# Hybrid layer: stick-breaking attention, gated convolution and gated feed-forward, prompt plus samples

A Trainium2 kernel in Tile, and a series of changes to it. Each change is traced through the code, then its result is given.

The kernel runs one layer over 512 prompt and 64 sample columns: eight attention heads, eight convolution groups, an output projection and a gated feed-forward. TensorE keeps program order through `tc.manual_schedule`. Each `product` calls `pipe.tick()` once per k step, and the `Pipeline` heap resumes generators such as `attend`, `values` and `keys_cached` at their due tick, so their matmuls fall between projection matmuls. Most operands are split into a high and a low F32R part, and each k step of a `product` takes three matmuls. Tile orders the engines and hands out slots: most tags of `t1` have one, `misc` in PSUM has two, and the weight tags have two each.

## The inputs

The reference program's inputs, by name, type and shape:

~~~text
x_prompt: float32 [1, 512, 2048]
x_sample: float32 [1, 64, 2048]
cache_k: float32 [1, 1, 512, 8, 128]
cache_v: float32 [1, 1, 512, 8, 128]
state_conv: float32 [1, 1, 2, 1024]
g_norm1: float32 [1, 2048]
w_in: float32 [1, 2048, 6144]
g_q: float32 [1, 128]
g_k: float32 [1, 128]
conv_w: float32 [1, 3, 1024]
g_attn_out: float32 [1, 1024]
g_conv_out: float32 [1, 1024]
w_out: float32 [1, 2048, 2048]
g_norm2: float32 [1, 2048]
w_gate: float32 [1, 2048, 5632]
w_up: float32 [1, 2048, 5632]
w_down: float32 [1, 5632, 2048]
~~~

## The kernel

This version passes the check below.

~~~python
import heapq
import math
from contextlib import ExitStack
import concourse.bass as bass
import concourse.tile as tile
from concourse import mybir
from concourse.masks import make_identity
from concourse._compat import with_exitstack
F32 = mybir.dt.float32
F32R = mybir.dt.float32r
AF = mybir.ActivationFunctionType
ALU = mybir.AluOpType
PSUM = bass.MemoryType.PSUM
P = 128
TP = 512
TS = 64
T = TP + TS
HALF = T // 2
HALVES = ((0, HALF), (HALF, T))
D = 2048
KD = D // P
NH = 8
AW = NH * P
NG = 8
CW = NG * P
FF = 5632
NFF = FF // P
CH = 4
EPS = 1e-6
NEG = -1.0e30
QB = TP // P
class Pipeline:
    def __init__(self):
        self.now, self.seq, self.heap = 0, 0, []
    def spawn(self, gen, delay=0):
        self.seq += 1
        heapq.heappush(self.heap, (self.now + delay, self.seq, gen))
    def run_due(self):
        while self.heap and self.heap[0][0] <= self.now:
            gen = heapq.heappop(self.heap)[2]
            try:
                self.spawn(gen, next(gen))
            except StopIteration:
                pass
    def tick(self):
        self.now += 1
        self.run_due()
    def flush(self):
        while self.heap:
            self.now = max(self.now, self.heap[0][0])
            self.run_due()
@with_exitstack
def tile_hybrid_stream_step(
    ctx: ExitStack,
    tc: tile.TileContext,
    x_prompt, x_sample, cache_k, cache_v, state_conv, g_norm1, w_in, g_q, g_k, conv_w,
    g_attn_out, g_conv_out, w_out, g_norm2, w_gate, w_up, w_down,
    y_prompt, y_sample, k_prompt, v_prompt, conv_prompt, k_sample, v_sample, conv_sample,
):
    nc = tc.nc
    mm = nc.tensor.matmul
    xp, xs = x_prompt[0], x_sample[0]
    ck, cv = cache_k[0, 0], cache_v[0, 0]
    w_in, w_out, w_gate, w_up, w_down = w_in[0], w_out[0], w_gate[0], w_up[0], w_down[0]
    yp, ys = y_prompt[0], y_sample[0]
    kp, vp, ks, vs = k_prompt[0, 0], v_prompt[0, 0], k_sample[0, 0], v_sample[0, 0]
    ctx.enter_context(tc.manual_schedule(engines={mybir.EngineType.PE}))
    nc.scalar.preload_act_table_set("natural_log_exp_and_others")
    const = ctx.enter_context(tc.tile_pool(name="const", bufs=1, side="left"))
    wpool = ctx.enter_context(tc.tile_pool(name="wpool", bufs=2, side="left"))
    rpool = ctx.enter_context(tc.tile_pool(name="rpool", bufs=1, side="left"))
    tmp = ctx.enter_context(tc.tile_pool(name="tmp", bufs=2, side="left"))
    xt_dram = tc.dram_tile([KD, P, T], F32, name="xt_dram")
    ps_pj = ctx.enter_context(tc.tile_pool(name="ps_pj", bufs=3, space=PSUM))
    specs = []
    def col_chunk(w, col):
        specs.append((w[:, col : col + P].rearrange("(k p) c -> p k c", p=P), KD, P))
    for h in range(NH):
        for j in range(3):
            col_chunk(w_in, j * AW + h * P)
    for g in range(NG):
        for j in (1, 2, 0):
            col_chunk(w_in, 3 * AW + j * CW + g * P)
    for half in range(2):
        for c in range(D // 256):
            specs.append((w_out[half * AW : (half + 1) * AW, c * 256 : (c + 1) * 256]
                          .rearrange("(k p) c -> p k c", p=P), NH, 256))
    def down_specs(c):
        for d in range(D // 512):
            specs.append((w_down[c * CH * P : (c + 1) * CH * P, d * 512 : (d + 1) * 512]
                          .rearrange("(k p) c -> p k c", p=P), CH, 512))
    NCHK = NFF // CH
    ff_order = []
    for c in range(NCHK):
        for j in range(CH):
            ff_order.append(("gu", c * CH + j))
            if j == 0 and c > 0:
                ff_order.append(("down", c - 1))
    ff_order.append(("down", NCHK - 1))
    for kind, i in ff_order:
        if kind == "gu":
            col_chunk(w_gate, i * P)
            col_chunk(w_up, i * P)
        else:
            down_specs(i)
    ready = []
    def weight_raw(i):
        src, nk, ncol = specs[i]
        raw = wpool.tile([P, 2048], F32, tag="raw", name=f"raw{i}")
        return raw, raw.rearrange("p (k c) -> p k c", k=nk), src
    def weight_split(i):
        nk = specs[i][1]
        hi = wpool.tile([P, 2048], F32R, tag="whi", name=f"whi{i}")
        lo = wpool.tile([P, 2048], F32R, tag="wlo", name=f"wlo{i}")
        ready.append((hi.rearrange("p (k c) -> p k c", k=nk), lo.rearrange("p (k c) -> p k c", k=nk)))
        return hi, lo
    def weight_parts(raw, hi, lo, a, b, lo_eng):
        nc.scalar.copy(out=hi[:, a:b], in_=raw[:, a:b])
        lo_eng.tensor_tensor(out=lo[:, a:b], in0=raw[:, a:b], in1=hi[:, a:b].bitcast(F32), op=ALU.subtract)
    def emit_weight(i):
        raw, raw3, src = weight_raw(i)
        hi, lo = weight_split(i)
        nc.sync.dma_start(out=raw3, in_=src)
        for a in (0, 1024):
            weight_parts(raw, hi, lo, a, a + 1024, nc.vector)
    pos = [0]
    def next_weight():
        i = pos[0]
        pos[0] += 1
        while len(ready) < min(i + 2, len(specs)):
            emit_weight(len(ready))
        out = ready[i]
        ready[i] = None
        return out
    pipe = Pipeline()
    def step(ps, whi, wlo, csl, xhi, xlo, k, nk, a, b):
        for n, (w_, x_) in enumerate(((whi, xhi), (wlo, xhi), (whi, xlo))):
            mm(ps, w_[:, k, csl], x_[:, k, a:b], start=(k == 0 and n == 0), stop=(k == nk - 1 and n == 2))
    def product(ps, whi, wlo, csl, xhi, xlo, nk, a, b):
        for k in range(nk):
            step(ps, whi, wlo, csl, xhi, xlo, k, nk, a, b)
            pipe.tick()
    def split(hi, lo, src, lo_eng=None):
        nc.scalar.copy(out=hi, in_=src)
        (lo_eng or nc.vector).tensor_tensor(out=lo, in0=src, in1=hi.bitcast(F32), op=ALU.subtract)
    ident = const.tile([P, P], F32, name="ident")
    make_identity(nc, ident)
    onef = const.tile([P, P], F32, name="onef")
    nc.vector.memset(onef, 1.0)
    oner = const.tile([P, P], F32R, name="oner")
    nc.vector.tensor_copy(oner, onef)
    neg1r = const.tile([P, P], F32R, name="neg1r")
    nc.vector.tensor_scalar(out=neg1r, in0=onef, scalar1=-1.0, scalar2=None, op0=ALU.mult)
    neg1f = const.tile([P, P], F32, name="neg1f")
    nc.vector.memset(neg1f, -1.0)
    trif = const.tile([P, P], F32, name="trif")
    nc.gpsimd.affine_select(out=trif, in_=neg1f, compare_op=ALU.is_ge, fill=0.0, base=0,
                            pattern=[[-1, P]], channel_multiplier=1)
    trir = const.tile([P, P], F32R, name="trir")
    nc.vector.tensor_copy(trir, trif)
    m01 = const.tile([P, P], F32, name="m01")
    nc.gpsimd.affine_select(out=m01, in_=onef, compare_op=ALU.is_ge, fill=0.0, base=-1,
                            pattern=[[1, P]], channel_multiplier=-1)
    mneg = const.tile([P, P], F32, name="mneg")
    nc.vector.tensor_scalar(out=mneg, in0=m01, scalar1=-NEG, scalar2=NEG, op0=ALU.mult, op1=ALU.add)
    s01 = const.tile([P, TS], F32, name="s01")
    nc.gpsimd.affine_select(out=s01, in_=onef[:, :TS], compare_op=ALU.is_ge, fill=0.0, base=TS - 1,
                            pattern=[[1, TS]], channel_multiplier=-1)
    nc.gpsimd.memset(s01[:TS, :], 0.0)
    sneg = const.tile([P, TS], F32, name="sneg")
    nc.vector.tensor_scalar(out=sneg, in0=s01, scalar1=-NEG, scalar2=NEG, op0=ALU.mult, op1=ALU.add)
    ps_z = tc.alloc_tile_pool(name="ps_z", bufs=1, space=PSUM)
    def misc(name):
        return ps_z.tile([P, 512], F32, tag="misc", name=name, bufs=2)
    rows = {}
    def load_vectors():
        r0 = 0
        for name, ap, n in (("gq", g_q[0], 1), ("gk", g_k[0], 1),
                            ("ga", g_attn_out[0], NH), ("gc", g_conv_out[0], NG),
                            ("cw", conv_w[0].rearrange("w d -> (w d)"), 3 * NG),
                            ("st", state_conv[0, 0].rearrange("w d -> (w d)"), 2 * NG), ("g2", g_norm2[0], KD)):
            rows[name] = r0
            nc.sync.dma_start(out=vraw[r0 : r0 + n, :], in_=ap.rearrange("(r c) -> r c", c=P))
            r0 += n
    g1c = const.tile([P, KD], F32, name="g1c")
    vec = const.tile([P, P], F32, name="vec")
    gqs = const.tile([P, 1], F32, name="gqs")
    def turn_vectors():
        ps = misc("ps_vec")
        nc.tensor.transpose(ps[:, :P], vraw, ident)
        nc.vector.tensor_copy(vec, ps[:, :P])
        nc.vector.tensor_scalar(out=gqs, in0=vec[:, rows["gq"] : rows["gq"] + 1], scalar1=1.0 / math.sqrt(P),
                                scalar2=None, op0=ALU.mult)
    epst = const.tile([P, 5], F32, name="epst")
    nc.vector.memset(epst, EPS)
    nhalf = const.tile([P, 5], F32, name="nhalf")
    nc.vector.memset(nhalf, -0.5)
    def col(name, i=0):
        return vec[:, rows[name] + i : rows[name] + i + 1]
    xpool = tc.alloc_tile_pool(name="xpool", bufs=1, side="right")
    xhi = xpool.tile([P, KD, T], F32R, name="xhi")
    xlo = xpool.tile([P, KD, T], F32R, name="xlo")
    apool = tc.alloc_tile_pool(name="apool", bufs=1, side="left")
    o_attn = apool.tile([P, NH, T], F32, name="o_attn")
    hpool = tc.alloc_tile_pool(name="hpool", bufs=1, side="left")
    vraw = hpool.tile([P, P], F32, name="vraw")
    nc.vector.memset(vraw, 0.0)
    g1raw = hpool.tile([KD, P], F32, name="g1raw")
    R1 = rpool.tile([P, T], F32, tag="R", name="R1", bufs=2)
    XCH = ((0, 1), (1, 2), (2, 4), (4, 6), (6, 8), (8, 12), (12, 16))
    SCH = ((0, 4), (4, 8), (8, 16))
    ssx = rpool.tile([P, 5, len(XCH)], F32, name="ssx")
    nc.vector.memset(ssx, 1.0)
    nc.vector.memset(ssx[:, 4, :], 0.0)
    nc.vector.memset(ssx[TS:, 4, :], 1.0)
    xin, xsn = {}, {}
    def load_x(c):
        k0, k1 = XCH[c]
        xin[c] = hpool.tile([P, 4, (k1 - k0) * P], F32, name=f"xin{c}")
        nc.sync.dma_start(out=xin[c], in_=xp[:, k0 * P : k1 * P].rearrange("(i p) c -> p i c", p=P))
    def load_s(c):
        k0, k1 = SCH[c]
        xsn[c] = hpool.tile([TS, (k1 - k0) * P], F32, name=f"xsn{c}")
        nc.sync.dma_start(out=xsn[c], in_=xs[:, k0 * P : k1 * P])
    def turn_samples(c):
        k0, k1 = SCH[c]
        pss = misc(f"psx_s{c}")
        for k in range(k1 - k0):
            nc.tensor.transpose(pss[:, k * TS : (k + 1) * TS], xsn[c][:, k * P : (k + 1) * P], ident[:TS, :TS])
        return pss
    def turn_x(kt, c, k, sc, pss):
        psx = ps_z.tile([P, 512], F32, tag=f"z{kt % 3}", name=f"psx{kt}")
        for i in range(4):
            nc.tensor.transpose(psx[:, i * P : (i + 1) * P], xin[c][:, i, k * P : (k + 1) * P], ident)
        if kt < NH:
            st = o_attn[:, kt, :]
        elif kt < KD - 1:
            st = hpool.tile([P, T], F32, tag="st", name=f"st{kt}", bufs=7)
        else:
            st = rpool.tile([P, T], F32, tag="R", name=f"st{kt}", bufs=2)
        nc.scalar.copy(out=st[:, :TP], in_=psx)
        ks_ = kt - SCH[sc][0]
        nc.scalar.copy(out=st[:, TP:], in_=pss[:, ks_ * TS : (ks_ + 1) * TS])
        stores.append((kt, st))
        nc.vector.tensor_scalar(out=xhi[:, kt, :], in0=st, scalar1=g1c[:, kt : kt + 1], scalar2=None, op0=ALU.mult)
        nc.vector.scalar_tensor_tensor(out=xlo[:, kt, :], in0=st, scalar=g1c[:, kt : kt + 1],
                                       in1=xhi[:, kt, :].bitcast(F32), op0=ALU.mult, op1=ALU.subtract)
    squares = [(c, i) for c in range(len(XCH)) for i in range(4)] + [(c, 4) for c in range(len(SCH))]
    def square(c, i):
        src = xin[c][:, i, :] if i < 4 else xsn[c]
        r = src.shape[0]
        nc.scalar.activation(out=src, in_=src, func=AF.Square, accum_out=ssx[:r, i, c : c + 1])
    LAG = 3
    stores = []
    with tc.manual_schedule(engines={mybir.EngineType.Activation, mybir.EngineType.DVE, mybir.EngineType.SP}):
        raw, raw3, src = weight_raw(0)
        hi, lo = weight_split(0)
        w0h, w0l = ready[0]
        def load_w0(q):
            nc.sync.dma_start(out=raw3[:, 4 * q : 4 * q + 4, :], in_=src[:, 4 * q : 4 * q + 4, :])
        load_x(0)
        load_s(0)
        nc.sync.dma_start(out=g1raw, in_=g_norm1[0].rearrange("(r c) -> r c", c=P))
        load_x(1)
        load_w0(0)
        load_x(2)
        load_x(3)
        load_s(1)
        load_w0(1)
        load_x(4)
        load_s(2)
        load_x(5)
        load_w0(2)
        load_x(6)
        load_w0(3)
        raw1, raw1v, src1 = weight_raw(1)
        hi1, lo1 = weight_split(1)
        nc.sync.dma_start(out=raw1v, in_=src1)
        q0ps = [ps_pj.tile([P, HALF], F32, tag="pj", name="pj") for _ in HALVES]
        for kt in range(KD + LAG):
            if kt == 14:
                load_vectors()
            if kt == KD - 1:
                raw2, raw2v, src2 = weight_raw(2)
                nc.sync.dma_start(out=raw2v, in_=src2)
                for kt_, st in stores:
                    nc.sync.dma_start(out=xt_dram[kt_], in_=st)
                stores.clear()
            for sc, (k0, k1) in enumerate(SCH):
                if kt == k0:
                    pss, psc = turn_samples(sc), sc
            if kt == 0:
                psg = misc("ps_g1")
                nc.tensor.transpose(psg[:, :KD], g1raw, ident[:KD, :KD])
                nc.vector.tensor_copy(out=g1c, in_=psg[:, :KD])
            for c, (k0, k1) in enumerate(XCH):
                if k0 <= kt < k1:
                    turn_x(kt, c, kt - k0, psc, pss)
            if kt in (0, 4, 8, 12):
                weight_parts(raw, hi, lo, kt * P, (kt + 4) * P, nc.gpsimd)
            if kt in (15, 16):
                weight_parts(raw1, hi1, lo1, (kt - 15) * 1024, (kt - 14) * 1024, nc.gpsimd)
            if kt >= 4 and squares and XCH[squares[0][0]][1] <= kt:
                square(*squares.pop(0))
            if kt >= LAG:
                for ps, (a, b) in zip(q0ps, HALVES):
                    step(ps, w0h, w0l, slice(0, P), xhi, xlo, kt - LAG, KD, a, b)
        pos[0] = 1
        while squares:
            square(*squares.pop(0))
        nc.sync.dma_start(out=xt_dram[KD - 1], in_=stores[0][1])
        turn_vectors()
        ssr = rpool.tile([P, 5], F32, name="ssr")
        nc.vector.reduce_sum(out=ssr, in_=ssx, axis=mybir.AxisListType.X)
        nc.vector.tensor_scalar(out=ssr, in0=ssr, scalar1=1.0 / D, scalar2=EPS, op0=ALU.mult, op1=ALU.add)
        rst = rpool.tile([P, 5], F32, name="rst")
        nc.gpsimd.tensor_tensor(out=rst, in0=ssr, in1=nhalf, op=ALU.pow)
    hi2, lo2 = weight_split(2)
    for a in (0, 1024):
        weight_parts(raw2, hi2, lo2, a, a + 1024, nc.vector)
    def row_scale():
        psr = misc("ps_r1")
        psr2 = misc("ps_r1s")
        for i in range(5):
            n = P if i < 4 else TS
            dst = psr[:, i * P : (i + 1) * P] if i < 4 else psr2[:, :TS]
            mm(dst, onef[:n, :], dg[:n, i, :n], start=True, stop=True)
        nc.vector.tensor_copy(R1[:, :TP], psr)
        nc.vector.tensor_copy(R1[:, TP:], psr2[:, :TS])
    hpool.release()
    def rsqrt_mean(dst, src, n, width):
        ms = tmp.tile([P, HALF], F32, tag="ms", name="ms", bufs=1)[:, :width]
        y = tmp.tile([P, HALF], F32, tag="y", name="y")[:, :width]
        t = tmp.tile([P, HALF], F32, tag="t", name="t", bufs=1)[:, :width]
        nc.vector.tensor_scalar(out=ms, in0=src, scalar1=1.0 / n, scalar2=EPS, op0=ALU.mult, op1=ALU.add)
        nc.scalar.activation(out=y, in_=ms, func=AF.Ln)
        nc.scalar.activation(out=y, in_=y, func=AF.Exp, scale=-0.5)
        nc.vector.tensor_tensor(out=t, in0=y, in1=y, op=ALU.mult)
        nc.vector.scalar_tensor_tensor(out=t, in0=t, scalar=-0.5, in1=ms, op0=ALU.mult, op1=ALU.mult)
        nc.vector.scalar_tensor_tensor(out=dst, in0=t, scalar=1.5, in1=y, op0=ALU.add, op1=ALU.mult)
    def channel_sums(src_hi, src_lo, a, b, name):
        ps = misc(name)[:, : b - a]
        mm(ps, oner, src_hi, start=True, stop=False)
        mm(ps, oner, src_lo, start=False, stop=True)
        return ps
    UW = T + 4
    cpool = tc.alloc_tile_pool(name="cpool", bufs=1, side="left")
    t1 = tc.alloc_tile_pool(name="t1", bufs=1, side="left")
    dg = t1.tile([P, 5, P], F32, tag="vtok", name="dg")
    for i in range(5):
        n = P if i < 4 else TS
        nc.vector.tensor_scalar(out=dg[:n, i, :n], in0=ident[:n, :n], scalar1=rst[:n, i : i + 1], scalar2=None,
                                op0=ALU.mult)
    def project(evac, banks=(None, None), defer=None):
        whi, wlo = next_weight()
        for bank, (a, b) in zip(banks, HALVES):
            if bank:
                ps = ps_z.tile([P, 512], F32, tag=bank, name="pjz")[:, :HALF]
            else:
                ps = ps_pj.tile([P, HALF], F32, tag="pj", name="pj")
            product(ps, whi, wlo, slice(0, P), xhi, xlo, KD, a, b)
            if defer is None:
                evac(ps, a, b)
            else:
                defer.append((evac, ps, a, b))
    lags = [0]
    def norm_evac(name, gcol, dst_f, dst_hi, dst_lo, first, after=None):
        E = t1.tile([P, T], F32, tag="E", name=f"E{name}", bufs=2)
        def rest(a, b, sh, sl):
            if first:
                lags[0] += 3
            yield 12 + lags[0] if first else 13
            ss = channel_sums(sh, sl, a, b, "ss")
            r = tmp.tile([P, HALF], F32, tag="r", name="r")
            rsqrt_mean(r, ss, P, HALF)
            nc.vector.scalar_tensor_tensor(out=dst_f[:, a:b], in0=E[:, a:b], scalar=gcol, in1=r,
                                           op0=ALU.mult, op1=ALU.mult)
            e = min(b, TP)
            split(dst_hi[:, a:e], dst_lo[:, a:e], dst_f[:, a:e])
            if after and b == T:
                pipe.spawn(after)
        def evac(ps, a, b):
            nc.vector.tensor_tensor(out=E[:, a:b], in0=ps, in1=R1[:, a:b], op=ALU.mult)
            sq = tmp.tile([P, HALF], F32, tag="sq", name="sq")
            sh = tmp.tile([P, HALF], F32R, tag="sh", name="sh")
            sl = tmp.tile([P, HALF], F32R, tag="sl", name="sl")
            nc.scalar.activation(out=sq, in_=E[:, a:b], func=AF.Square)
            split(sh, sl, sq)
            pipe.spawn(rest(a, b, sh, sl))
        return evac
    def to_tokens(src, name, dst):
        pa = misc(f"{name}a")
        for i in range(4):
            nc.tensor.transpose(pa[:, i * P : (i + 1) * P], src[:, i * P : (i + 1) * P], ident)
        nc.vector.tensor_copy(out=dst[:, 0:4, :].rearrange("p i c -> p (i c)"), in_=pa)
        yield 8
        pb = misc(f"{name}b")
        nc.tensor.transpose(pb[:, :P], src[:, T - P : T], ident)
        nc.scalar.copy(out=dst[:, 4, :], in_=pb[:, :P])
    def softplus(dst, ps, scratch):
        nc.scalar.activation(out=scratch, in_=ps, func=AF.Abs)
        nc.scalar.activation(out=scratch, in_=scratch, func=AF.Exp, scale=-1.0)
        nc.scalar.activation(out=scratch, in_=scratch, func=AF.Ln, bias=1.0)
        nc.vector.scalar_tensor_tensor(out=dst, in0=ps, scalar=0.0, in1=scratch, op0=ALU.max, op1=ALU.add)
    kw = dict(start=False, skip_group_check=True)
    def attend(h, st):
        qf, qh, ql, kf, kh, kl, kcT, cV = (st[n] for n in ("qf", "qh", "ql", "kf", "kh", "kl", "kcT", "cV"))
        yield 15 + (4 if h == 0 else 0)
        z = [ps_z.tile([P, 512], F32, tag=f"z{i}", name=f"z{i}") for i in range(3)]
        zb = [z[0], z[1][:, :384], z[2][:, :256], z[2][:, 256:384]]
        pr = [t1.tile([P, (T, 384, 384)[i]], F32, tag=f"pr{i}", name=f"pr{i}") for i in range(3)]
        pb = [pr[0][:, :512], pr[1], pr[2][:, :256], pr[2][:, 256:384]]
        ph = [t1.tile([P, (T, 384, 256)[i]], F32R, tag=f"ph{i}", name=f"ph{i}") for i in range(3)]
        pl = [t1.tile([P, (T, 384, 256)[i]], F32R, tag=f"pl{i}", name=f"pl{i}") for i in range(3)]
        width = (512, 384, 256)
        full = (512, 384, 384)
        def scores(i):
            kk, q0 = slice(i * P, (i + 1) * P), i * P
            if i == 3:
                mm(zb[i], kf[:, kk], qf[:, q0:TP], stop=False, **kw)
                return
            for n, (a_, b_) in enumerate(((kh, qh), (kl, qh), (kh, ql))):
                mm(zb[i], a_[:, kk], b_[:, q0:TP], start=(n == 0), stop=False, skip_group_check=True)
        for b in (2, 1, 0):
            parts = (2, 3) if b == 2 else (b,)
            w = full[b]
            for i in parts:
                scores(i)
            softplus(pr[b][:, :w], z[b][:, :w], pr[b][:, :w])
            for i in parts:
                nc.gpsimd.tensor_tensor(out=pb[i][:, :P], in0=pb[i][:, :P], in1=m01, op=ALU.mult)
            split(ph[b][:, : width[b]], pl[b][:, : width[b]], pr[b][:, : width[b]])
            if b == 2:
                nc.gpsimd.tensor_tensor(out=pb[2][:, P:], in0=pb[2][:, P:], in1=pb[3], op=ALU.add)
                s1h = t1.tile([P, 256], F32R, tag="s1h", name="s1h")
                s1l = t1.tile([P, 256], F32R, tag="s1l", name="s1l")
                split(s1h, s1l, pb[2])
            if b == 1:
                nc.gpsimd.tensor_tensor(out=pb[1][:, P:], in0=pb[1][:, P:], in1=pb[2], op=ALU.add)
                s0h = t1.tile([P, 384], F32R, tag="s0h", name="s0h")
                s0l = t1.tile([P, 384], F32R, tag="s0l", name="s0l")
                split(s0h, s0l, pb[1])
        zs = misc("zs")
        for b in (4, 3, 2, 1, 0):
            lk = kf[:, T - P : T] if b == 4 else kcT[:, b * P : (b + 1) * P]
            mm(zs[:, b * TS : b * TS + P], lk, qf[:, T - P : T], start=True, stop=True, skip_group_check=True)
        zc = t1.tile([P, 320], F32, tag="zc", name="zc")
        nc.scalar.copy(out=zc, in_=zs[:, TS : TS + 320])
        yield 2
        ktok = t1.tile([P, 5, P], F32, tag="ktok", name="ktok")
        yield from to_tokens(kf, "kt", ktok)
        nc.sync.dma_start(out=kp[:, h, :].rearrange("(i p) d -> p i d", p=P), in_=ktok[:, 0:4, :])
        nc.sync.dma_start(out=ks[:, h, :], in_=ktok[TS:, 4, :])
        def weights(b):
            for i in ((2, 3) if b == 2 else (b,)):
                nc.vector.scalar_tensor_tensor(out=zb[i][:, :P], in0=zb[i][:, :P], scalar=0.0, in1=mneg,
                                               op0=ALU.min, op1=ALU.add)
            nc.scalar.activation(out=pr[b][:, : full[b]], in_=z[b][:, : full[b]], func=AF.Exp)
            split(ph[b][:, : width[b]], pl[b][:, : width[b]], pr[b][:, : width[b]])
        yield 18
        mm(zb[3], trif, pb[3], stop=False, **kw)
        mm(zb[2][:, P:], neg1f, pb[3], stop=False, **kw)
        mm(zb[2], trir, ph[2], stop=False, **kw)
        mm(zb[2], trir, pl[2], stop=True, **kw)
        weights(2)
        yield 5
        mm(zb[1], trir, ph[1], stop=False, **kw)
        mm(zb[1], trir, pl[1], stop=False, **kw)
        mm(zb[1][:, P:], neg1r, s1h, stop=False, **kw)
        mm(zb[1][:, P:], neg1r, s1l, stop=True, **kw)
        weights(1)
        yield 5
        mm(zb[0], trir, ph[0][:, :TP], stop=False, **kw)
        mm(zb[0], trir, pl[0][:, :TP], stop=False, **kw)
        mm(zb[0][:, P:], neg1r, s0h, stop=False, **kw)
        mm(zb[0][:, P:], neg1r, s0l, stop=True, **kw)
        weights(0)
        yield 16
        vtok, vh, vl = st["vtok"], st["vh"], st["vl"]
        po = misc("po")
        mm(po[:, 384:512], vtok[:, 3, :], pb[3], start=True, stop=False, skip_group_check=True)
        for i in (2, 1, 0):
            for n, (a_, b_) in enumerate(((vh, ph[i]), (vl, ph[i]), (vh, pl[i]))):
                mm(po[:, i * P : 512], a_[:, i, :], b_[:, : 512 - i * P], stop=(i == 0 and n == 2), **kw)
        nc.scalar.copy(out=o_attn[:, h, :TP], in_=po)
        sp = t1.tile([P, T], F32, tag="pr0", name="sp")
        softplus(sp[:, :320], zc, sp[:, :320])
        nc.gpsimd.tensor_tensor(out=sp[:, 256:320], in0=sp[:, 256:320], in1=s01, op=ALU.mult)
        sh = t1.tile([P, T], F32R, tag="ph0", name="sph")
        sl = t1.tile([P, T], F32R, tag="pl0", name="spl")
        sums = sp[:, 320:]
        nc.gpsimd.tensor_copy(sums[:, 192:256], sp[:, 256:320])
        for b in (2, 1, 0):
            nc.gpsimd.tensor_tensor(out=sums[:, b * TS : (b + 1) * TS], in0=sums[:, (b + 1) * TS : (b + 2) * TS],
                                    in1=sp[:, (b + 1) * TS : (b + 2) * TS], op=ALU.add)
        split(sh, sl, sp)
        yield 18
        cz = misc("cz")
        mm(cz[:, :320], trir, sh[:, :320], start=True, stop=False, skip_group_check=True)
        mm(cz[:, :320], trir, sl[:, :320], stop=False, **kw)
        mm(cz[:, :256], neg1r, sh[:, 320:], stop=False, **kw)
        mm(cz[:, :256], neg1r, sl[:, 320:], stop=True, **kw)
        ws = t1.tile([P, 384], F32, tag="pr1", name="ws")
        nc.gpsimd.memset(ws[:, :TS], 0.0)
        nc.vector.tensor_tensor(out=ws[:, TS:], in0=cz[:, :320], in1=zc, op=ALU.add)
        nc.vector.scalar_tensor_tensor(out=ws[:, 320:], in0=ws[:, 320:], scalar=0.0, in1=sneg,
                                       op0=ALU.min, op1=ALU.add)
        nc.scalar.activation(out=ws[:, TS:], in_=ws[:, TS:], func=AF.Exp)
        yield 16
        os_ = misc("os")
        for b in range(5):
            lv = vtok[:, 4, :] if b == 4 else cV[:, b, :]
            mm(os_[:, :P], lv, ws[:, b * TS : b * TS + P], start=(b == 0), stop=(b == 4))
        nc.scalar.copy(out=o_attn[:, h, TP:], in_=os_[:, TS:P])
    def values(h, st, Ev):
        yield 5
        vtok = t1.tile([P, 5, P], F32, tag="vtok", name="vtok")
        yield from to_tokens(Ev, "vt", vtok)
        nc.sync.dma_start(out=vp[:, h, :].rearrange("(i p) d -> p i d", p=P), in_=vtok[:, 0:4, :])
        nc.sync.dma_start(out=vs[:, h, :], in_=vtok[TS:, 4, :])
        vh = t1.tile([P, 3, P], F32R, tag="vh", name="vh")
        vl = t1.tile([P, 3, P], F32R, tag="vl", name="vl")
        split(vh, vl, vtok[:, 0:3, :])
        st.update(vtok=vtok, vh=vh, vl=vl)
    def keys_cached(st, lag):
        yield lag
        kc = misc("kc")
        for i in range(4):
            nc.tensor.transpose(kc[:, i * P : (i + 1) * P], st["cK"][:, i, :], ident)
        st["kcT"] = t1.tile([P, TP], F32, tag="kcT", name="kcT")
        nc.scalar.copy(out=st["kcT"], in_=kc)
    def head(h):
        st = {}
        st["cK"] = t1.tile([P, 4, P], F32, tag="cK", name="cK")
        st["cV"] = t1.tile([P, 4, P], F32, tag="cV", name="cV", bufs=2)
        nc.sync.dma_start(out=st["cK"], in_=ck[:, h, :].rearrange("(i p) d -> p i d", p=P))
        nc.sync.dma_start(out=st["cV"], in_=cv[:, h, :].rearrange("(i p) d -> p i d", p=P))
        for n in ("q", "k"):
            st[n + "f"] = t1.tile([P, T], F32, tag=n + "f", name=n + "f")
            st[n + "h"] = t1.tile([P, TP], F32R, tag=n + "h", name=n + "h")
            st[n + "l"] = t1.tile([P, TP], F32R, tag=n + "l", name=n + "l")
        q_evac = norm_evac("q", gqs, st["qf"], st["qh"], st["ql"], h == 0)
        k_evac = norm_evac("k", col("gk"), st["kf"], st["kh"], st["kl"], h == 0, after=attend(h, st))
        pipe.spawn(keys_cached(st, 20 if h else 52))
        if h == 0:
            waiting = [(q_evac, ps, a, b) for ps, (a, b) in zip(q0ps, HALVES)]
            project(k_evac, (None, "z1"), waiting)
            row_scale()
            for evac, ps, a, b in waiting:
                evac(ps, a, b)
        else:
            project(q_evac)
            project(k_evac)
        Ev = t1.tile([P, T], F32, tag="E", name="Ev", bufs=2)
        def v_evac(ps, a, b):
            nc.vector.tensor_tensor(out=Ev[:, a:b], in0=ps, in1=R1[:, a:b], op=ALU.mult)
        project(v_evac, ("z2", None) if h == 0 else (None, None))
        pipe.spawn(values(h, st, Ev))
    for h in range(NH):
        head(h)
    cstate = rpool.tile([P, 2, 2, NG], F32, name="cstate")
    bt = {}
    def open_b():
        pipe.flush()
        t1.release()
        bt["pool"] = bpool = tc.alloc_tile_pool(name="bpool", bufs=1, side="left")
        bt["oc"] = bpool.tile([P, NG, T], F32, name="o_conv")
        bt["ah"] = bpool.tile([P, NH, T], F32R, name="mixa_hi")
        bt["al"] = bpool.tile([P, NH, T], F32R, name="mixa_lo")
    def make_mix(src, gname, hi, lo, rows_of):
        R = rpool.tile([P, T], F32, tag="R", name=f"R{gname}", bufs=2)
        for a, b in HALVES:
            acc = tmp.tile([P, HALF], F32, tag="acc", name="acc", bufs=1)
            for i in range(8):
                sq = acc if i == 0 else tmp.tile([P, HALF], F32, tag="sq", name="sqg")
                nc.scalar.activation(out=sq, in_=src[:, i, a:b], func=AF.Square)
                if i:
                    nc.gpsimd.tensor_tensor(out=acc, in0=acc, in1=sq, op=ALU.add)
            sh = tmp.tile([P, HALF], F32R, tag="sh", name="shg")
            sl = tmp.tile([P, HALF], F32R, tag="sl", name="slg")
            split(sh, sl, acc)
            yield rows_of
            ss = channel_sums(sh, sl, a, b, "ssg")
            rsqrt_mean(R[:, a:b], ss, 8 * P, HALF)
        for i in range(8):
            for a, b in HALVES:
                m = tmp.tile([P, HALF], F32, tag="r", name="m")
                nc.vector.scalar_tensor_tensor(out=m, in0=src[:, i, a:b], scalar=col(gname, i), in1=R[:, a:b],
                                               op0=ALU.mult, op1=ALU.mult)
                split(hi[:, i, a:b], lo[:, i, a:b], m)
            yield 2
    def conv_group(g):
        gates = []
        def evac_gc(ps, a, b):
            t = tmp.tile([P, HALF], F32, tag="sq", name="gcr")
            nc.vector.tensor_tensor(out=t, in0=ps, in1=R1[:, a:b], op=ALU.mult)
            nc.vector.tensor_tensor(out=t, in0=t, in1=R1[:, a:b], op=ALU.mult)
            gates.append(t)
        project(evac_gc)
        u = cpool.tile([P, UW], F32, tag="u", name="u")
        c = cpool.tile([P, UW - 2], F32, tag="c", name="c")
        nc.gpsimd.memset(u[:, 0:2], 0.0)
        for r in range(2):
            nc.gpsimd.tensor_copy(u[:, TP + 2 + r : TP + 3 + r], col("st", r * NG + g))
        def evac_hc(ps, a, b):
            t = gates[0] if a == 0 else gates[1]
            e = min(b, TP)
            nc.vector.tensor_tensor(out=u[:, a + 2 : e + 2], in0=ps[:, : e - a], in1=t[:, : e - a], op=ALU.mult)
            if b > TP:
                nc.vector.tensor_tensor(out=u[:, TP + 4 :], in0=ps[:, e - a :], in1=t[:, e - a :], op=ALU.mult)
        project(evac_hc)
        nc.gpsimd.tensor_copy(cstate[:, 0, :, g], u[:, TP : TP + 2])
        nc.gpsimd.tensor_copy(cstate[:, 1, :, g], u[:, UW - 2 : UW])
        nc.scalar.activation(out=c, in_=u[:, 0 : UW - 2], func=AF.Copy, scale=col("cw", g))
        for r in (1, 2):
            nc.vector.scalar_tensor_tensor(out=c, in0=u[:, r : UW - 2 + r], scalar=col("cw", r * NG + g), in1=c,
                                           op0=ALU.mult, op1=ALU.add)
        def evac_gb(ps, a, b):
            if not bt:
                open_b()
            o_conv = bt["oc"]
            t = tmp.tile([P, HALF], F32, tag="y", name="gbr")
            nc.vector.tensor_tensor(out=t, in0=ps, in1=R1[:, a:b], op=ALU.mult)
            e = min(b, TP)
            nc.vector.tensor_tensor(out=o_conv[:, g, a:e], in0=t[:, : e - a], in1=c[:, a:e], op=ALU.mult)
            if b > TP:
                nc.vector.tensor_tensor(out=o_conv[:, g, TP:], in0=t[:, e - a :], in1=c[:, TP + 2 :], op=ALU.mult)
        project(evac_gb)
    for g in range(NG):
        conv_group(g)
        if g == 1:
            pipe.spawn(make_mix(o_attn, "ga", bt["ah"], bt["al"], 30))
    pipe.flush()
    def state_out():
        yield 6
        pst = misc("ps_state")
        nc.tensor.transpose(pst[:32, :P], cstate.rearrange("p a r g -> p (a r g)"), ident)
        cst = rpool.tile([32, P], F32, name="cst")
        nc.scalar.copy(out=cst, in_=pst[:32, :P])
        nc.sync.dma_start(out=conv_prompt[0, 0].rearrange("r (g c) -> (r g) c", c=P), in_=cst[:16, :])
        nc.sync.dma_start(out=conv_sample[0, 0].rearrange("r (g c) -> (r g) c", c=P), in_=cst[16:, :])
    xpool.release()
    ypool = tc.alloc_tile_pool(name="ypool", bufs=1, side="right")
    x2 = ypool.tile([P, KD, T], F32, name="x2")
    mpool = tc.alloc_tile_pool(name="mpool", bufs=1, side="right")
    mixc_hi = mpool.tile([P, NG, T], F32R, name="mixc_hi")
    mixc_lo = mpool.tile([P, NG, T], F32R, name="mixc_lo")
    for kt in range(KD):
        nc.sync.dma_start(out=x2[:, kt, :], in_=xt_dram[kt])
    def out_proj(mhi, mlo, after=None):
        for c in range(D // 256):
            whi, wlo = next_weight()
            for j in range(2):
                kt = 2 * c + j
                for a, b in HALVES:
                    ps = ps_pj.tile([P, HALF], F32, tag="pj", name="pjo")
                    product(ps, whi, wlo, slice(j * P, (j + 1) * P), mhi, mlo, 8, a, b)
                    nc.vector.tensor_tensor(out=x2[:, kt, a:b], in0=ps, in1=x2[:, kt, a:b], op=ALU.add)
                if after:
                    after(kt)
    pipe.spawn(state_out())
    pipe.spawn(make_mix(bt["oc"], "gc", mixc_hi, mixc_lo, 40))
    out_proj(bt["ah"], bt["al"])
    pipe.flush()
    bt["pool"].release()
    cpool.release()
    apool.release()
    h2pool = tc.alloc_tile_pool(name="h2pool", bufs=1, side="left")
    h2hi = h2pool.tile([P, KD, T], F32R, name="h2hi")
    h2lo = h2pool.tile([P, KD, T], F32R, name="h2lo")
    acc2 = [h2pool.tile([P, HALF], F32, name=f"acc2_{i}") for i in range(2)]
    def after_b2(kt):
        nc.scalar.activation(out=h2hi[:, kt, :], in_=x2[:, kt, :], func=AF.Copy, scale=col("g2", kt))
        nc.vector.scalar_tensor_tensor(out=h2lo[:, kt, :], in0=x2[:, kt, :], scalar=col("g2", kt),
                                       in1=h2hi[:, kt, :].bitcast(F32), op0=ALU.mult, op1=ALU.subtract)
        for i, (a, b) in enumerate(HALVES):
            if kt == 0:
                nc.scalar.activation(out=acc2[i], in_=x2[:, kt, a:b], func=AF.Square)
            else:
                sq = tmp.tile([P, HALF], F32, tag="sq", name="sq2")
                nc.scalar.activation(out=sq, in_=x2[:, kt, a:b], func=AF.Square)
                nc.gpsimd.tensor_tensor(out=acc2[i], in0=acc2[i], in1=sq, op=ALU.add)
    out_proj(mixc_hi, mixc_lo, after_b2)
    R2 = rpool.tile([P, T], F32, tag="R", name="R2", bufs=2)
    parts2 = []
    for i in range(2):
        sh = tmp.tile([P, HALF], F32R, tag="sh", name="sh2")
        sl = tmp.tile([P, HALF], F32R, tag="sl", name="sl2")
        split(sh, sl, acc2[i])
        parts2.append((sh, sl))
    def row_scale2():
        for i, (a, b) in enumerate(HALVES):
            ss = channel_sums(*parts2[i], a, b, "ss2")
            rsqrt_mean(R2[:, a:b], ss, D, HALF)
    mpool.release()
    fpool = tc.alloc_tile_pool(name="fpool", bufs=1, side="right")
    turn = [0]
    def ps_tile(name):
        turn[0] += 1
        if turn[0] % 2:
            return ps_pj.tile([P, HALF], F32, tag="pj", name=name)
        return ps_z.tile([P, 512], F32, tag=f"z{turn[0] // 2 % 3}", name=name)[:, :HALF]
    hts = {}
    def gate_up(ft):
        hh = fpool.tile([P, T], F32R, tag="hh", name=f"hh{ft}", bufs=6)
        hl = fpool.tile([P, T], F32R, tag="hl", name=f"hl{ft}", bufs=6)
        hts[ft] = (hh, hl)
        ss = []
        def gate_evac(ps, a, b):
            gt = tmp.tile([P, HALF], F32, tag="y", name="gt")
            s = tmp.tile([P, HALF], F32, tag="r", name="s")
            nc.vector.tensor_tensor(out=gt, in0=ps, in1=R2[:, a:b], op=ALU.mult)
            nc.scalar.activation(out=s, in_=gt, func=AF.Silu)
            ss.append(s)
        whi, wlo = next_weight()
        waiting = []
        for a, b in HALVES:
            ps = ps_tile("pg")
            product(ps, whi, wlo, slice(0, P), h2hi, h2lo, KD, a, b)
            waiting.append((ps, a, b))
            if ft == 0 and a == 0:
                continue
            if ft == 0:
                row_scale2()
            for args in waiting:
                gate_evac(*args)
            waiting = []
        whi, wlo = next_weight()
        for i, (a, b) in enumerate(HALVES):
            ps = ps_tile("pu")
            product(ps, whi, wlo, slice(0, P), h2hi, h2lo, KD, a, b)
            ut = tmp.tile([P, HALF], F32, tag="sq", name="ut")
            nc.vector.tensor_tensor(out=ut, in0=ps, in1=R2[:, a:b], op=ALU.mult)
            nc.vector.tensor_tensor(out=ut, in0=ut, in1=ss[i], op=ALU.mult)
            split(hh[:, a:b], hl[:, a:b], ut)
    obs = {}
    def store_y(kt, half):
        c, j = kt // 2, kt % 2
        js = slice(j * P, (j + 1) * P)
        alone = c == KD // 2 - 1
        cs = slice(kt * P, (kt + 1) * P) if alone else slice(c * 256, (c + 1) * 256)
        if half == 0 and j == 0:
            obs["p"] = fpool.tile([P, 4, 256], F32, tag="ob", name="ob", bufs=2)
            obs["s"] = fpool.tile([TS, 256], F32, tag="obs", name="obs", bufs=2)
        ob, os_ = obs["p"], obs["s"]
        yield 5
        po = misc("pot")
        for i in (0, 1):
            nc.tensor.transpose(po[:, i * P : (i + 1) * P], x2[:, kt, (2 * half + i) * P : (2 * half + i + 1) * P], ident)
        if half:
            po2 = misc("pot2")
            nc.tensor.transpose(po2[:TS, :P], x2[:, kt, TP:], ident)
        nc.vector.tensor_copy(out=ob[:, 2 * half : 2 * half + 2, js],
                              in_=po[:, :256].rearrange("p (i c) -> p i c", i=2))
        sel = js if alone else slice(0, 256)
        if alone or j:
            nc.sync.dma_start(out=yp[2 * half * P : (2 * half + 2) * P, cs].rearrange("(i p) c -> p i c", p=P),
                              in_=ob[:, 2 * half : 2 * half + 2, sel])
        if half:
            nc.scalar.copy(out=os_[:, js], in_=po2[:TS, :P])
            if alone or j:
                nc.scalar.dma_start(out=ys[:, cs], in_=os_[:, sel])
    def down(c):
        last = c == NCHK - 1
        for d in range(D // 512):
            whi, wlo = next_weight()
            pss = {}
            def part(j, i, f):
                kt = 4 * d + j
                cs = slice(j * P, (j + 1) * P)
                a, b = HALVES[i]
                if f == 0:
                    pss[j, i] = ps_tile("pd")
                hh, hl = hts[c * CH + f]
                for n, (w_, x_) in enumerate(((whi, hh), (wlo, hh), (whi, hl))):
                    mm(pss[j, i], w_[:, f, cs], x_[:, a:b], start=(f == 0 and n == 0), stop=(f == CH - 1 and n == 2))
                pipe.tick()
                if f == CH - 1:
                    nc.vector.tensor_tensor(out=x2[:, kt, a:b], in0=pss[j, i], in1=x2[:, kt, a:b], op=ALU.add)
                    if last:
                        pipe.spawn(store_y(kt, i))
            if d == 0:
                order = [(j, i, f) for f in range(CH) for j in (0, 1) for i in (0, 1)]
                order += [(j, i, f) for j in (2, 3) for i in (0, 1) for f in range(CH)]
            else:
                order = [(j, i, f) for j in range(4) for i in (0, 1) for f in range(CH)]
            for args in order:
                part(*args)
    for kind, i in ff_order:
        if kind == "gu":
            gate_up(i)
        else:
            down(i)
    pipe.flush()
    ps_z.release()
    fpool.release()
    ypool.release()
    h2pool.release()
_INS = ["x_prompt", "x_sample", "cache_k", "cache_v", "state_conv", "g_norm1", "w_in", "g_q", "g_k", "conv_w",
        "g_attn_out", "g_conv_out", "w_out", "g_norm2", "w_gate", "w_up", "w_down"]
_OUTS = [((1, 512, 2048), "float32"), ((1, 64, 2048), "float32"),
         ((1, 1, 512, 8, 128), "float32"), ((1, 1, 512, 8, 128), "float32"), ((1, 1, 2, 1024), "float32"),
         ((1, 1, 64, 8, 128), "float32"), ((1, 1, 64, 8, 128), "float32"), ((1, 1, 2, 1024), "float32")]
def kernel(**inputs):
    import numpy as _np
    import concourse.bacc as _bacc
    import concourse.tile as _tile
    from concourse import mybir as _mybir
    from concourse.bass_utils import run_bass_kernel_spmd as _run
    nc = _bacc.Bacc("TRN2", target_bir_lowering=False, num_devices=1, dynamic_dma_scratch_size=1024)
    arrays, args = {}, []
    for name in _INS:
        a = _np.ascontiguousarray(inputs[name])
        arrays[f"in_{name}_dram"] = a
        args.append(nc.dram_tensor(f"in_{name}_dram", a.shape, _mybir.dt.from_np(a.dtype), kind="ExternalInput").ap())
    for i, (shape, dtype) in enumerate(_OUTS):
        dt = _mybir.dt.from_np(_np.dtype(dtype))
        args.append(nc.dram_tensor(f"out_{i}_dram", shape, dt, kind="ExternalOutput").ap())
    with _tile.TileContext(nc) as tc:
        tile_hybrid_stream_step(tc, *args)
    r = _run(nc, [arrays], core_ids=[0])
    return tuple(r.results[0][f"out_{i}_dram"] for i in range(len(_OUTS)))
~~~

## The check

Each version is built for the chip and then run in the instruction-level simulator with its race detector on. The run must end, and the outputs must be finite and agree with the reference within bounds. A version can fail by a data race (a PSUM bank conflict among them), a semaphore race, a deadlock, NaN or inf, wrong values, a read of memory that it has not written, or a refusal by the build. The simulator fills memory that was never written with NaN and refuses most reads of bytes that still belong to an earlier tile. Tile gives a tile its slot at its first write; tiles of one tag take their slots in the order in which the code first writes them, while other ready work may be reordered; a deadlock over slots is found when the kernel is built.

## Change 1, to the kernel above

~~~diff
--- before.py
+++ after.py
@@ -368,7 +368,7 @@
         E = t1.tile([P, T], F32, tag="E", name=f"E{name}", bufs=2)
         def rest(a, b, sh, sl):
             if first:
-                lags[0] += 3
+                lags[0] += 5
             yield 12 + lags[0] if first else 13
             ss = channel_sums(sh, sl, a, b, "ss")
             r = tmp.tile([P, HALF], F32, tag="r", name="r")
@@ -405,7 +405,7 @@
     kw = dict(start=False, skip_group_check=True)
     def attend(h, st):
         qf, qh, ql, kf, kh, kl, kcT, cV = (st[n] for n in ("qf", "qh", "ql", "kf", "kh", "kl", "kcT", "cV"))
-        yield 15 + (4 if h == 0 else 0)
+        yield 15 + (10 if h == 0 else 0)
         z = [ps_z.tile([P, 512], F32, tag=f"z{i}", name=f"z{i}") for i in range(3)]
         zb = [z[0], z[1][:, :384], z[2][:, :256], z[2][:, 256:384]]
         pr = [t1.tile([P, (T, 384, 384)[i]], F32, tag=f"pr{i}", name=f"pr{i}") for i in range(3)]
@@ -522,8 +522,8 @@
         vl = t1.tile([P, 3, P], F32R, tag="vl", name="vl")
         split(vh, vl, vtok[:, 0:3, :])
         st.update(vtok=vtok, vh=vh, vl=vl)
-    def keys_cached(st, lag):
-        yield lag
+    def keys_cached(st):
+        yield 20
         kc = misc("kc")
         for i in range(4):
             nc.tensor.transpose(kc[:, i * P : (i + 1) * P], st["cK"][:, i, :], ident)
@@ -541,7 +541,7 @@
             st[n + "l"] = t1.tile([P, TP], F32R, tag=n + "l", name=n + "l")
         q_evac = norm_evac("q", gqs, st["qf"], st["qh"], st["ql"], h == 0)
         k_evac = norm_evac("k", col("gk"), st["kf"], st["kh"], st["kl"], h == 0, after=attend(h, st))
-        pipe.spawn(keys_cached(st, 20 if h else 52))
+        pipe.spawn(keys_cached(st))
         if h == 0:
             waiting = [(q_evac, ps, a, b) for ps, (a, b) in zip(q0ps, HALVES)]
             project(k_evac, (None, "z1"), waiting)
~~~

Head 0's norm lags grow by 5 instead of 3 per half, its `attend` waits 25 ticks instead of 19, and `keys_cached` waits 20 ticks for every head. Two things are to be checked: whether head 0's `ws` is first written under tag `pr1` before head 1's `attend` first writes its `pr1`, and whether head 0's `zs` matmuls can run while head 1's `kc` awaits the `kcT` slot.

Each `project` gives 32 ticks; count them from head 0's k projection. The four `rest` generators start at 33 and the last yields 12 + 20, so `attend` starts at 65 and resumes at 90. Its yields 2, 8, 18, 5, 5, 16 and 18 put `cz` and `ws` at 162. Head 1's last norm resumes at 129 + 13 = 142, its `attend` at 157. Head 1's `pr1` is first written first, and `ws` waits for that single slot.

`kcT` has one slot, filled by head 0 at 21. Head 1's `kc` takes one of two `misc` slots at 85. Head 0's `zs` takes the other at 90 and runs, so this place holds.

At 157 head 1's `zs` takes a `misc` slot; its copy needs the one `zc` slot, which head 0 keeps until the addition into `ws`. At 162 `cz` takes the second, read only by that addition. At 166 head 1's `values` needs a slot for `pa`: zero remain. TensorE keeps program order, so the matmuls at 190 that `weights(1)` needs to release head 1's `pr1` never issue. The circle is closed.

Verdict: it deadlocks.

Result: the version deadlocked.

~~~text
DeadlockException: Deadlock detected!
Tile u_5614 (needed by I-5616, InstMemset from kernel.py::602) is waiting for a slot of tag 'u' (without tag= or offset=, a tile's tag is its name) of pool 'cpool' (bufs=1); all of that tag's slots are held by u_5212.
Tile cV_1505 (needed by I-1507, InstDMACopy from kernel.py::537) is waiting for a slot of tag 'cV' (without tag= or offset=, a tile's tag is its name) of pool 't1' (bufs=2); all of that tag's slots are held by cV_536, cV_847.
Tile cK_2111 (needed by I-2113, InstDMACopy from kernel.py::536) is waiting for a slot of tag 'cK' (without tag= or offset=, a tile's tag is its name) of pool 't1' (bufs=1); all of that tag's slots are held by cK_1504.
[cut]
~~~

## Change 2, to the kernel above

~~~diff
--- before.py
+++ after.py
@@ -522,8 +522,8 @@
         vl = t1.tile([P, 3, P], F32R, tag="vl", name="vl")
         split(vh, vl, vtok[:, 0:3, :])
         st.update(vtok=vtok, vh=vh, vl=vl)
-    def keys_cached(st, lag):
-        yield lag
+    def keys_cached(st):
+        yield 20
         kc = misc("kc")
         for i in range(4):
             nc.tensor.transpose(kc[:, i * P : (i + 1) * P], st["cK"][:, i, :], ident)
@@ -541,7 +541,7 @@
             st[n + "l"] = t1.tile([P, TP], F32R, tag=n + "l", name=n + "l")
         q_evac = norm_evac("q", gqs, st["qf"], st["qh"], st["ql"], h == 0)
         k_evac = norm_evac("k", col("gk"), st["kf"], st["kh"], st["kl"], h == 0, after=attend(h, st))
-        pipe.spawn(keys_cached(st, 20 if h else 52))
+        pipe.spawn(keys_cached(st))
         if h == 0:
             waiting = [(q_evac, ps, a, b) for ps, (a, b) in zip(q0ps, HALVES)]
             project(k_evac, (None, "z1"), waiting)
~~~

The wait in `keys_cached` becomes 20 ticks for every head, so head 0's cached keys are transposed during its k projection instead of its v projection. Two things are to be checked: whether the load of `cK` into space released by `hpool` depends on nothing TensorE issues after the `kc` transposes, and whether the `misc` slot of `kc` is freed without waiting on `row_scale` or later matmuls.

Head 0's `cK` is a tile of `t1`, opened on the left after `hpool.release()`. Its load therefore waits at most for the last accesses of `vraw`, `g1raw`, `xin`, `xsn` and the `st` tiles of `hpool`. On TensorE these are transposes into `ps_g1`, in `turn_x`, `turn_samples` and `turn_vectors`; elsewhere they are the squares, copies, splits and `xt_dram` stores. The opening block holds all of them. The new wait puts `kc` at tick 21 of the k projection, later in TensorE's program order, so the load depends on nothing behind `kc`.

`misc` has two slots, and the one of `ps_vec` returns with the copy into `vec`. `kc` has one reader, `nc.scalar.copy(out=st["kcT"], in_=kc)`. That copy needs the four transposes and the `kcT` slot, which no earlier tile holds, in the same space from `hpool`. It needs no later matmul, so both slots can return for `psr` and `psr2` at tick 32. `attend` starts at 57 and finds `st["kcT"]` set.

Verdict: it passes the check.

Result: the version passed the check.

## Change 3, to the kernel above

~~~diff
--- before.py
+++ after.py
@@ -368,8 +368,8 @@
         E = t1.tile([P, T], F32, tag="E", name=f"E{name}", bufs=2)
         def rest(a, b, sh, sl):
             if first:
-                lags[0] += 3
-            yield 12 + lags[0] if first else 13
+                lags[0] += 5
+            yield 12 + lags[0] if first else 12
             ss = channel_sums(sh, sl, a, b, "ss")
             r = tmp.tile([P, HALF], F32, tag="r", name="r")
             rsqrt_mean(r, ss, P, HALF)
~~~

Head 0's norm lags grow by 5 instead of 3 per half, and the other heads' norms wait 12 ticks instead of 13. Two things are to be checked: whether head 0's `ws` is first written under tag `pr1` before head 1's `attend` first writes its `pr1`, and whether head 0's `os_` gets a `misc` slot while head 1's `values` waits for `vtok`.

Each `project` gives 32 ticks, counted from head 0's k projection. Head 0's last `rest` starts at 33 and yields 32, so `attend` starts at 65 and resumes at 84. Its yields 2, 8, 18, 5, 5, 16 and 18 put `cz` and `ws` at 156, queued at 138. Head 1's last norm starts at 129 and resumes at 141; its `attend` is queued then, also for 156. The heap breaks equal times by `seq`, so head 0 runs first and `ws` is written before head 1's `pr1`. The earlier `pr1` tile was last read by `weights(1)` at 117.

Head 0's `os_` is due at 172. `vtok` has one slot, kept by head 0 until `os_` reads `vtok[:, 4, :]`. At 166 head 1's `attend` places its second `kt` transpose, whose `misc` slot returns with the copy into `ktok`. `values` then puts `pa` in a slot that waits for `vtok`. Its next `misc` tile comes at 174, and head 2's `kc` at 181. The addition into `ws` at 156 frees `zc`, so head 1's `zs` gives its slot back. One of two slots is free at 172, so `os_` runs and releases `vtok` and `ws`.

Verdict: it passes the check.

Result: the version passed the check.

## Change 4, on top of change 2

~~~diff
--- before.py
+++ after.py
@@ -104,22 +104,18 @@
         else:
             down_specs(i)
     ready = []
-    def weight_raw(i):
+    def weight_tiles(i):
         src, nk, ncol = specs[i]
         raw = wpool.tile([P, 2048], F32, tag="raw", name=f"raw{i}")
-        return raw, raw.rearrange("p (k c) -> p k c", k=nk), src
-    def weight_split(i):
-        nk = specs[i][1]
         hi = wpool.tile([P, 2048], F32R, tag="whi", name=f"whi{i}")
         lo = wpool.tile([P, 2048], F32R, tag="wlo", name=f"wlo{i}")
         ready.append((hi.rearrange("p (k c) -> p k c", k=nk), lo.rearrange("p (k c) -> p k c", k=nk)))
-        return hi, lo
+        return raw, hi, lo, raw.rearrange("p (k c) -> p k c", k=nk), src
     def weight_parts(raw, hi, lo, a, b, lo_eng):
         nc.scalar.copy(out=hi[:, a:b], in_=raw[:, a:b])
         lo_eng.tensor_tensor(out=lo[:, a:b], in0=raw[:, a:b], in1=hi[:, a:b].bitcast(F32), op=ALU.subtract)
     def emit_weight(i):
-        raw, raw3, src = weight_raw(i)
-        hi, lo = weight_split(i)
+        raw, hi, lo, raw3, src = weight_tiles(i)
         nc.sync.dma_start(out=raw3, in_=src)
         for a in (0, 1024):
             weight_parts(raw, hi, lo, a, a + 1024, nc.vector)
@@ -253,8 +249,7 @@
     LAG = 3
     stores = []
     with tc.manual_schedule(engines={mybir.EngineType.Activation, mybir.EngineType.DVE, mybir.EngineType.SP}):
-        raw, raw3, src = weight_raw(0)
-        hi, lo = weight_split(0)
+        raw, hi, lo, raw3, src = weight_tiles(0)
         w0h, w0l = ready[0]
         def load_w0(q):
             nc.sync.dma_start(out=raw3[:, 4 * q : 4 * q + 4, :], in_=src[:, 4 * q : 4 * q + 4, :])
@@ -273,16 +268,15 @@
         load_w0(2)
         load_x(6)
         load_w0(3)
-        raw1, raw1v, src1 = weight_raw(1)
-        hi1, lo1 = weight_split(1)
-        nc.sync.dma_start(out=raw1v, in_=src1)
+        w1 = weight_tiles(1)
+        nc.sync.dma_start(out=w1[3], in_=w1[4])
         q0ps = [ps_pj.tile([P, HALF], F32, tag="pj", name="pj") for _ in HALVES]
         for kt in range(KD + LAG):
             if kt == 14:
                 load_vectors()
             if kt == KD - 1:
-                raw2, raw2v, src2 = weight_raw(2)
-                nc.sync.dma_start(out=raw2v, in_=src2)
+                w2 = weight_tiles(2)
+                nc.sync.dma_start(out=w2[3], in_=w2[4])
                 for kt_, st in stores:
                     nc.sync.dma_start(out=xt_dram[kt_], in_=st)
                 stores.clear()
@@ -299,7 +293,7 @@
             if kt in (0, 4, 8, 12):
                 weight_parts(raw, hi, lo, kt * P, (kt + 4) * P, nc.gpsimd)
             if kt in (15, 16):
-                weight_parts(raw1, hi1, lo1, (kt - 15) * 1024, (kt - 14) * 1024, nc.gpsimd)
+                weight_parts(*w1[:3], (kt - 15) * 1024, (kt - 14) * 1024, nc.gpsimd)
             if kt >= 4 and squares and XCH[squares[0][0]][1] <= kt:
                 square(*squares.pop(0))
             if kt >= LAG:
@@ -315,9 +309,8 @@
         nc.vector.tensor_scalar(out=ssr, in0=ssr, scalar1=1.0 / D, scalar2=EPS, op0=ALU.mult, op1=ALU.add)
         rst = rpool.tile([P, 5], F32, name="rst")
         nc.gpsimd.tensor_tensor(out=rst, in0=ssr, in1=nhalf, op=ALU.pow)
-    hi2, lo2 = weight_split(2)
     for a in (0, 1024):
-        weight_parts(raw2, hi2, lo2, a, a + 1024, nc.vector)
+        weight_parts(*w2[:3], a, a + 1024, nc.vector)
     def row_scale():
         psr = misc("ps_r1")
         psr2 = misc("ps_r1s")
@@ -368,7 +361,7 @@
         E = t1.tile([P, T], F32, tag="E", name=f"E{name}", bufs=2)
         def rest(a, b, sh, sl):
             if first:
-                lags[0] += 3
+                lags[0] += 5
             yield 12 + lags[0] if first else 13
             ss = channel_sums(sh, sl, a, b, "ss")
             r = tmp.tile([P, HALF], F32, tag="r", name="r")
@@ -405,7 +398,7 @@
     kw = dict(start=False, skip_group_check=True)
     def attend(h, st):
         qf, qh, ql, kf, kh, kl, kcT, cV = (st[n] for n in ("qf", "qh", "ql", "kf", "kh", "kl", "kcT", "cV"))
-        yield 15 + (4 if h == 0 else 0)
+        yield 15 + (10 if h == 0 else 0)
         z = [ps_z.tile([P, 512], F32, tag=f"z{i}", name=f"z{i}") for i in range(3)]
         zb = [z[0], z[1][:, :384], z[2][:, :256], z[2][:, 256:384]]
         pr = [t1.tile([P, (T, 384, 384)[i]], F32, tag=f"pr{i}", name=f"pr{i}") for i in range(3)]
~~~

`weight_raw` and `weight_split` merge into `weight_tiles`, head 0's norm lags grow by 5 per half, and its `attend` waits 25 ticks. Two things are to be checked: whether the `whi` and `wlo` tiles of chunk 2 take their slots only after chunk 0's last readers, and whether head 0's `ws` is first written under tag `pr1` before head 1's `attend` first writes its `pr1`.

`w2 = weight_tiles(2)` calls `tile()` for `whi` and `wlo` at `kt` 15, but a slot is taken at the first write, `weight_parts(*w2[:3], a, a + 1024, nc.vector)` after the block. Chunk 0's last readers, the `step` matmuls of `kt` 18, precede it. `ready` holds three entries when `next_weight` asks for three. This place holds.

Count ticks from head 0's k projection, 32 per `project`. Head 0's last `rest` resumes at 33 + 32 = 65 and `attend` at 90; 72 more ticks of yields put `cz` and `ws` at 162. Head 1's `attend` resumes at 129 + 13 + 15 = 157, so its `pr1` takes the single slot first.

At 157 head 1's `zs` takes one of two `misc` slots; its copy waits for `zc`, which head 0 keeps until the addition into `ws`. At 162 `cz` takes the other, read only by that addition. At 166 head 1's `values` finds no slot for `pa`. TensorE stops there in program order, before the matmuls at 190 that `weights(1)` needs to release head 1's `pr1`, for which `ws` waits.

Verdict: it deadlocks.

Result: the version deadlocked.

~~~text
DeadlockException: Deadlock detected!
Tile u_5614 (needed by I-5616, InstMemset from kernel.py::595) is waiting for a slot of tag 'u' (without tag= or offset=, a tile's tag is its name) of pool 'cpool' (bufs=1); all of that tag's slots are held by u_5212.
Tile cV_1505 (needed by I-1507, InstDMACopy from kernel.py::530) is waiting for a slot of tag 'cV' (without tag= or offset=, a tile's tag is its name) of pool 't1' (bufs=2); all of that tag's slots are held by cV_536, cV_847.
Tile cK_2111 (needed by I-2113, InstDMACopy from kernel.py::529) is waiting for a slot of tag 'cK' (without tag= or offset=, a tile's tag is its name) of pool 't1' (bufs=1); all of that tag's slots are held by cK_1504.
[cut]
~~~

## Change 5, to the kernel above

~~~diff
--- before.py
+++ after.py
@@ -308,16 +308,12 @@
         pos[0] = 1
         while squares:
             square(*squares.pop(0))
-        nc.sync.dma_start(out=xt_dram[KD - 1], in_=stores[0][1])
         turn_vectors()
         ssr = rpool.tile([P, 5], F32, name="ssr")
         nc.vector.reduce_sum(out=ssr, in_=ssx, axis=mybir.AxisListType.X)
         nc.vector.tensor_scalar(out=ssr, in0=ssr, scalar1=1.0 / D, scalar2=EPS, op0=ALU.mult, op1=ALU.add)
         rst = rpool.tile([P, 5], F32, name="rst")
         nc.gpsimd.tensor_tensor(out=rst, in0=ssr, in1=nhalf, op=ALU.pow)
-    hi2, lo2 = weight_split(2)
-    for a in (0, 1024):
-        weight_parts(raw2, hi2, lo2, a, a + 1024, nc.vector)
     def row_scale():
         psr = misc("ps_r1")
         psr2 = misc("ps_r1s")
~~~

The separate store to `xt_dram[KD - 1]` and the explicit split of weight chunk 2 after the opening block are removed. Two things are to be checked: whether every slice of `xt_dram` that is loaded into `x2` has been written by a remaining store, and whether `next_weight` still puts a loaded and split chunk 2 into `ready` before its first use.

`turn_x` appends `(kt, st)` to `stores`. At `kt` 15 the loop `for kt_, st in stores:` stands ahead of the `turn_x` call, so it stores entries 0 to 14 and `stores.clear()` empties the list. Only then does `turn_x` append entry 15. The deleted `nc.sync.dma_start(out=xt_dram[KD - 1], in_=stores[0][1])` was the store of that entry. Later `for kt in range(KD):` loads all 16 slices into `x2`: 15 written, 16 read. `xt_dram[15]` is read unwritten.

For chunk 2, `pos[0]` is 1 and `ready` has two entries at the first `next_weight`, which asks for three. `emit_weight(2)` then allocates a fresh `raw`, loads it, splits it and appends to `ready` before the v projection takes index 2. The earlier `raw2` load is merely unused, and its slot is freed after the DMA. This place holds.

The simulator fills the unwritten slice with NaN, and the load into `x2[:, 15, :]` reads it. On a chip columns 1920 to 2047 would start from stray bytes, so the result is wrong there too.

Verdict: it produces NaN or inf.

Result: the version produced NaN or inf.

~~~text
NonfiniteError: xt_dram_72 has 73728 nan elements, 100%
~~~
